# A change to a kernel

A Trainium2 kernel in raw Bass. Each change is traced through the code before it is run; then its result is given, and at the end why.

## The inputs

From the reference program:

~~~python
D_MODEL = 1024
BATCH = 1
SEQ = 256
DEPTH = 1
N_MIXERS = 2
ATT_HEADS = 8
ATT_HEAD_DIM = D_MODEL // ATT_HEADS
MOBA_BLOCK = 256
MOBA_TOPK = 3
MOBA_QUERY_CHUNK = 32
MLSTM_HEADS = 8
MLSTM_DV = D_MODEL // MLSTM_HEADS
MLSTM_DQK = MLSTM_DV // 2
MLSTM_CHUNK = 64
GATE_SOFTCAP = 15.0
D_FF = 4 * D_MODEL
RMS_EPS = 1e-6
N_ATTN_LAYERS = (DEPTH + N_MIXERS - 1) // N_MIXERS
N_MLSTM_LAYERS = DEPTH // N_MIXERS
DEPTH_2 = 2
N_A_LAYERS = DEPTH_2 // 2
N_B_LAYERS = DEPTH_2 - N_A_LAYERS
HGRN_EXPAND = 128
HGRN_HEADS = D_MODEL // HGRN_EXPAND
HGRN_DK = HGRN_EXPAND
HGRN_DV = D_MODEL // HGRN_HEADS
HGRN_D_KEY = HGRN_HEADS * HGRN_DK
HGRN_D_VAL = HGRN_HEADS * HGRN_DV
HGRN_CHUNK = 64
NSA_HEADS = 16
NSA_KV_HEADS = 4
NSA_GROUP = NSA_HEADS // NSA_KV_HEADS
NSA_HEAD_DIM = D_MODEL // NSA_HEADS
NSA_Q_WIDTH = NSA_HEADS * NSA_HEAD_DIM
N_BRANCH = 3
CMP_BLOCK = 32
CMP_STRIDE = 16
CMP_HIDDEN = 256
SEL_BLOCK = 64
N_SELECT = 16
WINDOW = 512
Q_BLOCK = 128
ROPE_THETA = 10000.0
def setup_inputs(seed=0):
    out = dict(first_inputs(seed))
    for name, value in second_inputs(seed + 1).items():
        if name != "x":
            out[name + "_2"] = value
    return out
def setup_inputs(seed=0):
    import zlib
    import numpy as np
    out = dict(_drawn_inputs(seed))
    spreads = {}
    factors = {'ada_b_2': 3.36,
     'norm_mix_2': 8.0,
     'norm_ffn_2': 8.0,
     'hgrn_out_norm_2': 8.0,
     'kv_ada_b_2': 8.0,
     'kv_norm_2': 28.311,
     'nsa_k_norm_2': 28.271,
     'cmp_pos_2': 34.426,
     'nsa_q_norm_2': 28.24}
    for name, (base, spread) in spreads.items():
        noise = np.random.default_rng([zlib.crc32(name.encode()), seed]).standard_normal(out[name].shape)
        drawn = base * np.exp(spread * noise) if base else spread * noise
        out[name] = __import__('jax').numpy.asarray(drawn.astype(out[name].dtype))
    for name, factor in factors.items():
        out[name] = (out[name] * factor).astype(out[name].dtype)
    return out
~~~

## The kernel

This version passes the check below. Parts that the changes do not touch are left out, as marked.

~~~python
from contextlib import ExitStack
import numpy as np
import concourse.bass as bass
from concourse import mybir
F32 = mybir.dt.float32
F32R = mybir.dt.float32r
BF16 = mybir.dt.bfloat16
ALU = mybir.AluOpType
ACT = mybir.ActivationFunctionType
AX = mybir.AxisListType.X
P = 128
T = 256
TT = T // P
D = 1024
KD = D // P
# ... lines 16 to 29 left out
Q_QKV = 0
Q_WO = Q_QKV + N_QKV
Q_FF1 = Q_WO + N_ACC
Q_HIN = Q_FF1 + N_FF1
Q_HOUT = Q_HIN + N_HIN
Q_F2A = Q_HOUT + N_ACC
# ... lines 36 to 48 left out
M_L0, M_L1, M_L2, M_KV, M_L3, M_END = 0, 6, 12, 18, 22, 28
# ... lines 50 to 58 left out
VR = {"mix_pre": 0, "ffn_pre": 8, "mix2": 16, "ffn2": 32, "kvn": 48, "pos": 56}
def constants():
    t = np.arange(P)
    ident = np.eye(P, dtype=np.float32)
    q, k = t[:, None], t[None, :]
    dist = np.concatenate([np.where(k <= q, k - q, NEG), k - (q + P) + 0 * q, np.where(k <= q, k - q, NEG)], 1)
    caus = np.concatenate([np.where(k <= q, 0, NEG), 0.0 * (k + q), np.where(k <= q, 0, NEG)], 1)
    ml = np.zeros((P, NL + 2, P), np.float32)
    mask = np.zeros((P, NL - 1, P // 2), np.float32)
    u, x = t[:, None], t[None, :]
    for i, m in enumerate(LEVELS):
        mid = x // (2 * m) * (2 * m) + m
        second = x >= mid
        ml[:, i] = np.where(second, (u >= mid) & (u <= x), (u > x) & (u < mid))
        if i:
            later = x[:, (x[0] // m) % 2 == 1]
            mask[:, i - 1] = (u // (2 * m) == later // (2 * m)) & (u < later // (2 * m) * (2 * m) + m)
    ml[:, NL] = u > x
    ml[:, NL + 1] = u <= x
    inv = 1.0 / (10000.0 ** (np.arange(0, DN, 2, dtype=np.float32) / np.float32(DN)))
    ang = np.arange(T, dtype=np.float32)[:, None] * inv[None, :].astype(np.float32)
    rope = np.stack([np.cos(ang), np.sin(ang)], 1).astype(np.float32)
    rope = rope.reshape(TT, P, 2 * (DN // 2)).transpose(1, 0, 2).reshape(P, -1)
    tok = np.arange(T).reshape(TT, P).T
    seen = (np.arange(NCMP) * CS + CB - 1)[None, None, :] <= tok[:, :, None]
    cmask = np.concatenate([np.where(seen, 0.0, NEG), np.full((P, TT, 1), NEG)], 2).reshape(P, -1)
    selv = np.zeros((P, 2, 8, 16), np.float32)
    for c in range(NCMP):
        for h in range(NKV):
            for hq in range(NH):
                if hq // NG == h:
                    selv[c * NKV + h, hq // 8, hq % 8, c] = 1
    bm = (t[:, None] // 16 == np.arange(8)[None, :]).astype(np.float32)
    f = lambda a: np.ascontiguousarray(a.reshape(P, -1), dtype=np.float32)
    return {
        "k_small": f(np.concatenate([ident, rope, cmask, seen.any(2), bm], 1)),
        "k_select": f(selv),
        "k_dist": f(np.concatenate([dist, caus], 1)),
        "k_levels": f(np.concatenate([ml.reshape(P, -1), mask.reshape(P, -1)], 1)),
    }
# ... lines 99 to 105 left out
def build(nc, a, out):
    with ExitStack() as ctx:
        def sb(name, shape, dt=F32):
            return ctx.enter_context(nc.sbuf_tensor(name, shape, dt))
        def sem(name):
            return ctx.enter_context(nc.semaphore(name))
        raw = sb("raw", [P, 4, 2048])
        whi = sb("whi", [P, 4, 2048], F32R)
        wlo = sb("wlo", [P, 4, 2048], F32R)
        adaw = sb("adaw", [P, 2, 2048])
        crow = sb("crow", [P, D])
        xhi = sb("xhi", [P, KD, T], F32R)
        xlo = sb("xlo", [P, KD, T], F32R)
        hhi = sb("hhi", [P, 4, T], F32R)
        hlo = sb("hlo", [P, 4, T], F32R)
# ... lines 121 to 128 stand in the diff
        stat = sb("stat", [P, 64])
        ss = stat[:, 0:2]
        rstd = stat[:, 2:4]
# ... lines 132 to 134 left out
        identb = sb("identb", [P, P], BF16)
        causb = sb("causb", [P, 384], BF16)
        AR = 16592
        arena = sb("arena", [P, AR])
        psum = ctx.enter_context(nc.psum_tensor("psum", [P, 8, 512], F32))
# ... lines 140 to 142 left out
        ident = cst("ident")
        def area(lo, *shape):
            n = int(np.prod(shape))
            v = arena[:, lo:lo + n]
            if len(shape) == 1:
                return v
            names = "abcde"[:len(shape)]
            return v.rearrange(f"p ({' '.join(names)}) -> p {' '.join(names)}", **{k: s for k, s in zip(names, shape)})
# ... lines 151 to 158 stand in the diff
        qkv = area(0, TT, 3 * D)
        qkT = area(6144, 2, 512)
        pb1 = area(7936, 2, 384)
# ... lines 162 to 233 left out
        raw_full = [sem(f"raw_full{s}") for s in range(4)]
        hi_ready = [sem(f"hi_ready{s}") for s in range(4)]
        lo_ready = [sem(f"lo_ready{s}") for s in range(4)]
        used = [sem(f"used{s}") for s in range(4)]
        ada_full = [sem(f"ada_full{s}") for s in range(2)]
# ... lines 239 to 246 stand in the diff
        p_sq, p_rstd, p_res = [sem("p_" + s) for s in ("sq", "rstd", "res")]
        evac_a, evac_d = sem("evac_a"), sem("evac_d")
        acc_done, acc_half = sem("acc_done"), sem("acc_half")
        half_hi, half_lo = sem("half_hi"), sem("half_lo")
        act_done, gate_done, h_turned, h_sq, h_hi, h_lo = [sem(s) for s in ("act_done", "gate_done", "h_turned", "h_sq", "h_hi", "h_lo")]
        bg_turned, bg_saved = sem("bg_turned"), sem("bg_saved")
        a_qk, a_qks, a_s, a_m, a_e, a_pt, a_pts, a_o, a_os = [sem("a_" + s) for s in ("qk", "qks", "s", "m", "e", "pt", "pts", "o", "os")]
        t_turned, t_hi, t_x = sem("t_turned"), sem("t_hi"), sem("t_x")
        lev_in, dist_in, bias_ready = sem("lev_in"), sem("dist_in"), sem("bias_ready")
        g_d, g_f = sem("g_d"), sem("g_f")
        r_qk, r_qks, r_e, r_ee, r_z, r_k, r_s, r_am, r_o, r_os = [
            sem("r_" + s) for s in ("qk", "qks", "e", "ee", "z", "k", "s", "am", "o", "os")]
        r_k7, r_c, r_cs = sem("r_k7"), sem("r_c"), sem("r_cs")
        g_hi, g_lo, ml_ready = sem("g_hi"), sem("g_lo"), sem("ml_ready")
        r_ms, r_rs, r_n = sem("r_ms"), sem("r_rs"), sem("r_n")
        nsa_in, norms_in = sem("nsa_in"), sem("norms_in")
        dve, actc, poolc = sem("dve_chain"), sem("act_chain"), sem("pool_chain")
        k_ = {n: sem("k_" + n) for n in ("even", "evens", "wgh", "wgl", "flat", "hid", "hidst", "hidT", "hids", "kc", "kcs", "sq", "rs", "kcd", "kct", "kcts",
                                         "vb", "vbs", "krope", "kT", "kTs", "g", "gts", "gT", "gs", "gm", "qsq", "ksq", "qT", "qTs", "qr0", "qr1", "qrT", "qrTs",
                                         "cs", "cm", "ce", "cp", "cT", "cTs", "co", "cos", "tables", "clear", "free", "mask")}
        w_s, w_m, w_e, w_pt, w_pts, w_o, w_os, w_sum, v_one = [sem("w_" + s) for s in ("s", "m", "e", "pt", "pts", "o", "os", "sum", "one")]
        out_done = sem("out_done")
# ... lines 269 to 295 left out
        def _(sp):
            def free_slot(s, n):
                if isinstance(n, int) and n == Q_CMP + 1:
                    sp.wait_ge(used[s], n)
                elif not isinstance(n, int) or n > 0:
                    wait(sp, hi_ready[s], n)
                    wait(sp, lo_ready[s], n)
            def wide(w, s, n, nb, width=512):
                free_slot(s, n)
                v = w.rearrange("(h kt p) n -> h p kt n", h=2, p=P)[s % 2]
                dst = raw[:, s, 0:4 * width].rearrange("p (k n) -> p k n", k=4)
                sp.dma_start(dst, v[:, :, bass.ds(nb * width, width)]).then_inc(raw_full[s], 32)
            def deep(w, s, n, g, kt=2):
# ... lines 309 to 311 left out
                sp.dma_start(dst, v[:, bass.ds(g * kt, kt), :]).then_inc(raw_full[s], 32)
            def gated(w, s, n, fb):
# ... lines 314 to 316 left out
                sp.dma_start(dst[:, :, 0:256], v[:, :, bass.ds(fb * 256, 256)]).then_inc(raw_full[s], 16)
                sp.dma_start(dst[:, :, 256:512], v[:, :, bass.ds(fb * 256 + FFN, 256)]).then_inc(raw_full[s], 16)
            def pair(w, s, n, c0, c1):
# ... lines 320 to 322 left out
                sp.dma_start(dst[:, :, 0:256], v[:, :, bass.ds(c0, 256)]).then_inc(raw_full[s], 16)
                sp.dma_start(dst[:, :, 256:512], v[:, :, bass.ds(c1, 256)]).then_inc(raw_full[s], 16)
            def ada(w, half, m, nb):
                if not isinstance(m, int) or m > 0:
                    sp.wait_ge(ada_used[half], m)
                dst = adaw[:, half, :].rearrange("p (c k) -> p c k", c=2)
                sp.dma_start(dst, w.rearrange("(c p) k -> p c k", p=P)[:, bass.ds(nb * 4 + 2 * half, 2), :]).then_inc(ada_full[half], 16)
# ... lines 330 to 343 stand in the diff
                    if t < N_QKV:
                        wide(w, s, t + Q_QKV, 2 * t + s // 2)
                    else:
                        deep(a["attn_w_o"][0], s, Q_WO, s)
# ... lines 348 to 435 left out
            for s, n in ((2, Q_KVB), (3, Q_KVB), (0, Q_CMP), (1, Q_CMP)):
                free_slot(s, n)
                j, half = (0, s - 2) if s > 1 else (1, s)
                sp.dma_start(raw[:, s, :].rearrange("p (k n) -> p k n", k=8),
                             a["cmp_w1_2"][j].rearrange("(g k p) n -> g p k n", g=2, p=P)[half]).then_inc(raw_full[s], 32)
# ... lines 441 to 450 left out
            for i in range(TT):
                for f in range(2):
                    c = slice(512 * f, 512 * f + 512)
                    sp.wait_ge(p_res, 10 + 2 * i + f + 1)
                    sp.dma_start(out[0].rearrange("(i p) d -> p i d", p=P)[:, i, c], res[:, i, c]).then_inc(out_done, 16)
            sp.wait_ge(out_done, 64)
        @block.gpsimd
# ... lines 458 to 463 stand in the diff
            def rsqrt(src, dst, tmp, n, mean, done):
                chain(gp.tensor_scalar(tmp, src, mean, EPS, ALU.mult, ALU.add))
                gp.tensor_tensor(dst, tmp, n, ALU.pow).then_inc(done, 1)
            def norm(j, i):
                pool.wait_ge(n_sq, 2 * j + i + 1)
                rsqrt(ss[:, i:i + 1], rstd[:, i:i + 1], stat[:, 40 + i:41 + i], mhalf[:, 0:1], 1.0 / D, n_rstd)
# ... lines 470 to 476 left out
            def pair_rsqrt(p):
                pool.wait_ge(r_ms, 2 * p + 2)
# ... lines 479 to 485 stand in the diff
            for i in range(TT):
                post(0, i)
            norms(1)
            pool.wait_ge(p_res, 2)
            gp.dma_start(gain_b[:], a["norm_ffn_post"][0].partition_broadcast(P)).then_inc(gain_in, 16)
# ... lines 491 to 494 left out
            gp.dma_start(lev, a["k_levels"]).then_inc(lev_in, 16)
            pool.wait_ge(n_x, 12)
            gp.memset(am[0], 0.0)
            gp.memset(am[1], 0.0).then_inc(pool_set, 1)
            pool.wait_ge(ada_used[0], A_HOUT)
            pool.wait_ge(ada_used[1], A_HOUT)
            for n in range(2 * HH):
# ... lines 502 to 510 left out
                if i == 0:
                    gp.tensor_tensor(ke7[h % 2], ee[0][:, NL, :], kT, ALU.mult).then_inc(r_k7, 1)
# ... lines 513 to 546 left out
            for g in range(2):
# ... lines 548 to 550 left out
                for j in range(2):
                    pos = vcol[:, VR["pos"] + 16 * j + 8 * g:VR["pos"] + 16 * j + 8 * g + 8]
# ... lines 553 to 570 left out
            for u in range(UNITS):
# ... lines 572 to 578 left out
                gp.tensor_tensor(o, o, og2[u % 2], ALU.add).then_inc(w_sum, 1)
            norms(5)
        @block.scalar
        def _(act):
            sc = nc.scalar
            chain = Chain(act, actc)
            unsent = [0] * 4
            def split(s, n, width=2048):
                act.wait_ge(raw_full[s], 32 * n + (32 - 32 * unsent[s]))
                if not isinstance(n, int) or n > 0:
                    act.wait_ge(used[s], n)
                if isinstance(n, int) and n == Q_HOUT:
                    act.wait_ge(norms_in, 16)
                    sc.mul(whi[:, s, :], raw[:, s, :], onb).then_inc(hi_ready[s], 1)
                else:
                    sc.copy(whi[:, s, 0:width], raw[:, s, 0:width]).then_inc(hi_ready[s], 1)
            def split_halves(n, u):
                act.wait_ge(raw_full[0], 32 * n + (32 - 32 * unsent[0]))
                act.wait_ge(used[0], n)
                sc.copy(whi[:, 0, 0:1024], raw[:, 0, 0:1024]).then_inc(half_hi, 1)
                sc.copy(whi[:, 0, 1024:2048], raw[:, 0, 1024:2048]).then_inc(hi_ready[0], 1)
            def norm_square(j, i):
                act.wait_ge(p_res, 2 * (j - 1) + i + 1)
# ... lines 602 to 608 stand in the diff
                if i == 0:
                    act.wait_ge(acc_done, k + 1)
                else:
                    act.wait_ge(used[3], ACC_END[k] + 1)
                sc.activation(junk[:, i, :], psum[:, 2 * i:2 * i + 2, :].rearrange("p b n -> p (b n)"), ACT.Square,
                              accum_out=stat[:, 36 + i:37 + i]).then_inc(p_sq, 1)
            def turn_high(k, b):
                act.wait_ge(t_turned, 4 * k + b + 1)
                sc.copy(xhi[:, 2 * b:2 * b + 2, :], psum[:, 4 + b, :].rearrange("p (k t) -> p k t", k=2)).then_inc(t_hi, 1)
            def turn(k):
                for b in range(4):
                    turn_high(k, b)
# ... lines 621 to 642 stand in the diff
                act.wait_ge(x_in[i], 16)
                sc.activation(y[:, i, :], res[:, i, :], ACT.Square, accum_out=ss[:, i:i + 1]).then_inc(n_sq, 1)
# ... lines 645 to 650 stand in the diff
            for h in range(H1):
                ins = sc.mul(slopeb[:, h, :], ident, 2.0 ** -(8.0 * (h + 1) / H1))
            ins.then_inc(bias_ready, 1)
            act.wait_ge(bias_ready, 1)
            def evac_scaled(t, p):
                act.wait_ge(used[2 * p + 1], t + (Q_QKV + 1))
                act.wait_ge(n_rstd, 1)
                sc.mul(qkv[:, 0, bass.ds(t * 1024 + p * 512, 512)], psum[:, 2 * p, :], rstd[:, 0:1]).then_inc(evac_a, 1)
            def qk_scale(h, bank):
# ... lines 660 to 663 left out
                sc.copy(qkT[:, h % 2, T:2 * T], psum[:, bank, T:2 * T]).then_inc(a_qks, 1)
# ... lines 665 to 695 left out
            norm_high(1, 0)
            post(0, 1)
            norm_square(1, 0)
            norm_high(1, 1)
# ... lines 700 to 706 stand in the diff
                for i in range(TT):
                    act.wait_ge(n_rstd, 2 + i + 1)
                    sc.activation(relu[:, i, :], psum[:, (0 if first else 4) + i, :], ACT.Relu, scale=rstd[:, i:i + 1]).then_inc(act_done, 1)
                split(1, t + (Q_FF1 + 1))
                split(2, t + Q_FF1)
                for b in range(2):
# ... lines 713 to 716 left out
                    if last and b == 1:
                        act.wait_ge(used[3], t + Q_FF1)
                    sc.copy(hhi[:, 2 * b:2 * b + 2, :], sq[:, 2 * b:2 * b + 2, :]).then_inc(h_hi, 1)
# ... lines 720 to 801 left out
            act.wait_ge(pool_set, 2)
# ... lines 803 to 821 left out
            def up_starts(q0, k, j):
# ... lines 823 to 825 left out
                norm_high(k, 0)
                norm_high(k, 1)
# ... lines 828 to 834 stand in the diff
                for i in range(TT):
                    sc.activation(sil[:, i, :], psum[:, (0 if first else 4) + i, 0:256], ACT.Silu).then_inc(act_done, 1)
# ... lines 837 to 844 left out
                sc.copy(hhi[:, h0:h0 + 2, :], psum[:, 6, :].rearrange("p (k t) -> p k t", k=2)).then_inc(h_hi, 1)
# ... lines 846 to 856 left out
            sc.copy(wgh[:, :, 0:48], wgs).then_inc(k_["wgh"], 1)
# ... lines 858 to 864 left out
            sc.copy(gT[0:48, :], psum[0:48, 4, 0:T]).then_inc(k_["gts"], 1)
# ... lines 866 to 966 left out
        def _(v):
            ve = nc.vector
            chain = Chain(v, dve)
            def split(s, n, width=2048):
                v.wait_ge(hi_ready[s], n + 1)
                if isinstance(n, int) and n == Q_HOUT:
                    v.wait_ge(norms_in, 16)
                    ve.scalar_tensor_tensor(wlo[:, s, :], raw[:, s, :], onb, whi[:, s, :].bitcast(F32), ALU.mult,
                                            ALU.subtract).then_inc(lo_ready[s], 1)
                else:
                    ve.tensor_tensor(wlo[:, s, 0:width], raw[:, s, 0:width], whi[:, s, 0:width].bitcast(F32),
                                     ALU.subtract).then_inc(lo_ready[s], 1)
            def split_halves(n, u):
                v.wait_ge(half_hi, u)
                ve.tensor_tensor(wlo[:, 0, 0:1024], raw[:, 0, 0:1024], whi[:, 0, 0:1024].bitcast(F32), ALU.subtract).then_inc(half_lo, 1)
                v.wait_ge(hi_ready[0], n + 1)
                ve.tensor_tensor(wlo[:, 0, 1024:2048], raw[:, 0, 1024:2048], whi[:, 0, 1024:2048].bitcast(F32),
                                 ALU.subtract).then_inc(lo_ready[0], 1)
            def ada(m, half):
                v.wait_ge(ada_full[half], 16 * m + 16)
                for j in range(2):
                    w = adaw[:, half, j * D:(j + 1) * D]
                    ins = ve.scalar_tensor_tensor(w, w, 1.0, crow[:], ALU.mult, ALU.mult,
                                                  accum_out=adacol[:, bass.ds(m * 4 + (2 * half + j), 1)])
                ins.then_inc(ada_used[half], 1)
            def mods(key, gain, upto, n=24):
# ... lines 993 to 999 stand in the diff
            def affine_cols(c, gain):
                chain(ve.tensor_copy(sh[:], adacol[:, c:c + 8]))
                chain(ve.scalar_tensor_tensor(gs[:], adacol[:, c + 8:c + 16], 1.0, vcol[:, gain:gain + 8], ALU.add, ALU.mult))
# ... lines 1003 to 1006 left out
            def normed_tile(k, j, i, shift=True):
                affine(k, j, i, 0, shift)
                affine(k, j, i, 1, shift)
# ... lines 1010 to 1016 stand in the diff
                    dst = xf[:, kt, i * P:(i + 1) * P]
                    if shift:
                        ins = ve.tensor_scalar(dst, src, gs[:, kt:kt + 1], sh[:, kt:kt + 1], ALU.mult, ALU.add)
                    else:
                        ins = ve.tensor_scalar(dst, src, gs[:, kt:kt + 1], None, ALU.mult)
                ins.then_inc(n_affine, 1)
            def low(k, i, g):
                v.wait_ge(n_hi, 4 * k + 2 * i + g + 1)
                c = slice(i * P, (i + 1) * P)
                ve.tensor_tensor(xlo[:, 4 * g:4 * g + 4, c], xf[:, 4 * g:4 * g + 4, c],
                                 xhi[:, 4 * g:4 * g + 4, c].bitcast(F32), ALU.subtract).then_inc(n_x, 1)
            def turn_low(k, b):
                v.wait_ge(t_hi, 4 * k + b + 1)
                ve.tensor_tensor(xlo[:, 2 * b:2 * b + 2, :], psum[:, 4 + b, :].rearrange("p (k t) -> p k t", k=2),
                                 xhi[:, 2 * b:2 * b + 2, :].bitcast(F32), ALU.subtract).then_inc(t_x, 1)
# ... lines 1032 to 1034 left out
            def evac(n, p, dst):
                v.wait_ge(used[2 * p + 1], n + 1)
                ve.tensor_copy(dst, psum[:, 2 * p + 1, 0:dst.shape[-1]]).then_inc(evac_d, 1)
            def gained(k, i):
# ... lines 1039 to 1041 left out
                else:
                    v.wait_ge(used[3], ACC_END[k] + 1)
# ... lines 1044 to 1046 left out
            def gated_half(k, i, f, slot=3):
# ... lines 1048 to 1052 left out
                else:
                    v.wait_ge(used[slot], ACC_END[k] + 1)
# ... lines 1055 to 1067 left out
                    added(i, 0, 1)
                    gated_half(k, i, 1)
                    added(i, 1, 2).then_inc(p_res, 1)
# ... lines 1071 to 1086 stand in the diff
            def qkv_step(t, first=False, last=False):
                def evac_scaled(p):
                    v.wait_ge(used[2 * p + 1], t + (Q_QKV + 1))
# ... lines 1090 to 1154 left out
            split(0, Q_FF1)
            split(1, Q_FF1)
            residual(0, 0)
            normed_tile(1, 1, 0, False)
            residual(0, 1)
# ... lines 1160 to 1166 stand in the diff
                    ada(m, 0)
                    ada(m, 1)
                split(1, t + (Q_FF1 + 1))
                if more is not None:
                    ada(more, 0)
                    ada(more, 1)
                split(2, t + Q_FF1)
                for b in range(2):
                    v.wait_ge(h_hi, 2 * t + b + 1)
                    ve.tensor_tensor(hlo[:, 2 * b:2 * b + 2, :], sq[:, 2 * b:2 * b + 2, :],
                                     hhi[:, 2 * b:2 * b + 2, :].bitcast(F32), ALU.subtract).then_inc(h_lo, 1)
# ... lines 1178 to 1236 left out
            def pick(h):
# ... lines 1238 to 1241 left out
                for l, m in enumerate(LEVELS[1:]):
                    src = s2[:, :, 64 + 64 * l:128 + 64 * l].rearrange("p i (j r) -> p i j r", r=m)
# ... lines 1244 to 1285 left out
            def split_one(n, c):
                if c == 0:
                    v.wait_ge(hi_ready[1], n + 1)
                w = slice(1024 * c, 1024 * c + 1024)
                ins = ve.tensor_tensor(wlo[:, 1, w], raw[:, 1, w], whi[:, 1, w].bitcast(F32), ALU.subtract)
                if c == 1:
                    ins.then_inc(lo_ready[1], 1)
            def up_starts(q0, k, j, g, m=None):
# ... lines 1294 to 1302 left out
                normed_tile(k, j, 1)
                gate_save(g, 2)
            up_starts(Q_F2A, 3, 3, 1, A_HOUT)
            def mlp2(t, q0, hb, gb, m=None, first=False, nxt=2048, last=False, end=False):
# ... lines 1307 to 1313 stand in the diff
                    ada(m, 1 if end else 0)
                for i in range(TT):
                    v.wait_ge(act_done, 2 * t + (gb + 16 + i + 1))
# ... lines 1317 to 1330 left out
                ve.tensor_tensor(hlo[:, h0:h0 + 2, :], psum[:, 6, :].rearrange("p (k t) -> p k t", k=2),
                                 hhi[:, h0:h0 + 2, :].bitcast(F32), ALU.subtract).then_inc(h_lo, 1)
# ... lines 1333 to 1510 left out
        def _(pe):
            te = nc.tensor
            def mm(dst, lhsT, rhs, start=True, stop=True, open_=False):
                return te.matmul(dst, lhsT, rhs, start=start, stop=stop, skip_group_check=open_)
            def three(dst, lhi, llo, s, c0, n, start, stop, open_=False):
                wh, wl = whi[:, s, c0:c0 + n], wlo[:, s, c0:c0 + n]
                mm(dst, lhi, wh, start, False, open_)
# ... lines 1518 to 1526 stand in the diff
                x = y if j > 1 else res
                for kt in range(KD):
                    g, q = kt // 4, kt % 4
                    ins = te.transpose(psum[:, 4 + 2 * i + g, q * P:(q + 1) * P], x[:, i, kt * P:(kt + 1) * P], ident)
                    if q == 3:
                        ins.then_inc(n_turned, 1)
            def keep(n, bank):
                for _ in range(n):
                    mm(psum[:, bank, 0:384], identb[:], causb[:])
# ... lines 1536 to 1544 left out
            def item_ready(s, n):
                pe.wait_ge(lo_ready[s], n + 1)
            def project(n, g, width=512, fresh=None, between=None, last=None):
                for p in range(2):
# ... lines 1549 to 1551 left out
                    for half in range(2):
                        s = 2 * p + half
                        item_ready(s, n)
                        for i in range(TT):
                            if fresh is not None and p == 0:
                                pe.wait_ge(n_x, 4 * fresh + 2 * i + half + 1)
# ... lines 1558 to 1562 left out
            def project_part(n, p, half, i, width=512):
                s = 2 * p + half
                for k in range(4):
                    kt = 4 * half + k
                    ins = three(psum[:, 2 * p + i, 0:width], xhi[:, kt, i * P:(i + 1) * P], xlo[:, kt, i * P:(i + 1) * P],
                                s, k * width, width, kt == 0, kt == KD - 1)
                if i == TT - 1:
                    ins.then_inc(used[s], 1)
                return ins
# ... lines 1572 to 1586 left out
            def accumulate(n, turned, gated=None, late=None, next_norm=None, early_high=False, second=None):
# ... lines 1588 to 1629 left out
                for i in range(TT):
                    for f in range(2):
                        for s in (2, 3):
# ... lines 1633 to 1640 left out
                            if i == 1 and f == 1:
                                ins.then_inc(used[s], 1)
                            elif s == 3:
                                ins.then_inc(acc_done if f else acc_half, 1)
            def gate(key, k, bank=4):
                pe.wait_ge(aff_ready, ("order", 0, 1, "kv", 2, 3).index(key))
                wait(pe, bg_saved, k)
                for kt in range(KD):
                    c = LCOL[key] + 16 + kt
                    ins = mm(psum[:, bank + kt // 4, (kt % 4) * P:(kt % 4 + 1) * P], adacol[:, c:c + 1].to_broadcast([P, P]), ident)
                ins.then_inc(bg_turned, 1)
# ... lines 1652 to 1676 stand in the diff
                    for i in range(TT):
                        ins = te.transpose(psum[:, bank, j * T + i * P:j * T + (i + 1) * P],
                                           qkv[:, i, j * D + h * DH1:j * D + (h + 1) * DH1], ident)
                ins.then_inc(a_qk, 1)
            def head_scores(g, bank):
# ... lines 1682 to 1685 left out
                mm(psum[:, bank, P:384], x[:, P:T], x[:, T:2 * T], False, True, True).then_inc(a_s, 1)
# ... lines 1687 to 1756 left out
            def up_halves(n, u):
                for c in range(2):
                    if c == 0:
                        pe.wait_ge(half_lo, u)
                    else:
                        item_ready(0, n)
                    for i in range(TT):
                        for k in (2 * c, 2 * c + 1):
                            ins = three(psum[:, 4 + i, :], xhi[:, k, i * P:(i + 1) * P], xlo[:, k, i * P:(i + 1) * P],
                                        0, k * 512, 512, k == 0, False)
                ins.then_inc(used[0], 1)
# ... lines 1768 to 1772 left out
            def last_down(n, kts, h0=0, slots=(2, 3)):
                for i in range(TT):
                    for f in range(2):
                        for j, s in enumerate(slots):
# ... lines 1777 to 1782 left out
                            if i == 1 and f == 1:
                                ins.then_inc(used[s], 1)
                            elif j == 1:
                                ins.then_inc(acc_done if f else acc_half, 1)
            def down(n, kts, slots=(2, 3)):
                for s in slots:
# ... lines 1789 to 1795 left out
                    ins.then_inc(used[s], 1)
            def hidden1(t):
                pe.wait_ge(act_done, 2 * t + 2)
                for b in range(2):
                    for q in range(2):
                        for i in range(TT):
                            kt = 2 * b + q
# ... lines 1803 to 1809 stand in the diff
            def step1(t, begun=False):
                if not begun:
                    up(t + Q_FF1)
                pe.wait_ge(h_lo, 2 * t)
                down(t + (Q_FF1 - 1), 2)
# ... lines 1815 to 1835 left out
            def exponents(n):
# ... lines 1837 to 1841 left out
                parts = [(0, MLr[:, 0:512]), (512, MLr[:, 512:1024])] if i == 0 else [(0, MLr[:, 0:512]), (512, MLr[:, 512:896]), (896, MLx)]
# ... lines 1843 to 1912 left out
            def mlp2(q0, hb, gb, j, fresh, gated, gates, more=False):
                def step(t, begun=False):
                    if not begun:
                        up(t + q0)
                    pe.wait_ge(h_lo, t + hb)
# ... lines 1918 to 1924 stand in the diff
                open_acc()
                step(1, True)
# ... lines 1927 to 1942 left out
            keep(12, 6)
            for i in range(TT):
                for half in range(2):
                    item_ready(half, Q_NQ)
                    pe.wait_ge(n_x, 16 + 2 * i + half + 1)
# ... lines 1948 to 1954 stand in the diff
                    ins = mm(psum[:, 4, 0:T], w[:, k, :], x[:, k, :], k == 0 and n == 0, k == KD - 1 and n == 2)
            ins.then_inc(k_["g"], 1)
            for i in range(TT):
                for half in range(2):
                    item_ready(2 + half, Q_NQ)
# ... lines 1960 to 1968 left out
            for i in range(TT):
                for half in range(2):
                    item_ready(half, Q_KVA)
                    pe.wait_ge(n_x, 20 + 2 * i + half + 1)
# ... lines 1973 to 1981 left out
            pe.wait_ge(k_["gs"], 1)
# ... lines 1983 to 2134 left out
            def late_ob(b):
                pe.wait_ge(w_sum, 2 * NKV if b == 3 else 2 * NKV - 2)
                pe.wait_ge(w_os, UNITS)
# ... lines 2138 to 2155 stand in the diff
    build(nc, args, out)
    r = run(nc, [arrays], core_ids=[0])
    return r.results[0]["out_0"]
~~~

## The check

Each version is built for the chip and then run in the instruction-level simulator with its race detector on. The run must end, and the outputs must be finite and agree with the reference within bounds. A version can fail by a data race, a semaphore race, a deadlock, NaN or inf, wrong values, a read of memory that it has not written, or a refusal by the build. The simulator fills memory that was never written with NaN and refuses most reads of bytes that still belong to an earlier tile.

## Change 1, to the kernel above

~~~diff
--- before.py
+++ after.py
@@ -121,8 +121,8 @@
         res = sb("res", [P, TT, D])
         gain_b = sb("gain_b", [P, D])
         small = sb("small", [P, SMALL_W])
-        vcol = sb("vcol", [P, 88])
-        bcol = sb("bcol", [P, 4 * M_END])
+        cols = sb("cols", [P, 88 + 4 * M_END])
+        vcol, bcol = cols[:, 0:88], cols[:, 88:88 + 4 * M_END]
         adacol = sb("adacol", [P, 4 * M_END])
         gs = sb("gs", [P, KD])
         sh = sb("sh", [P, KD])
@@ -151,8 +151,6 @@
         y = area(AR - 4096, TT, D)
         xf = area(AR - 2048, KD, T)
         junk = area(8192, TT, D)
-        vrow1 = area(11600, P)
-        vrow2 = area(11728, P)
         dist = area(7936, 768)
         distb = area(11860, 192).bitcast(BF16)
         slopeb = area(7168, 512).bitcast(BF16).rearrange("p (h t) -> p h t", t=P)
@@ -239,8 +237,8 @@
         ada_used = [sem(f"ada_used{s}") for s in range(2)]
         c_in = sem("c_in")
         consts_in, x_in, vec_in = sem("consts_in"), [sem(f"x_in{i}") for i in range(TT)], sem("vec_in")
-        mix_in, mix_turned, gs_ready = sem("mix_in"), sem("mix_turned"), sem("gs_ready")
-        vec_turned, vec_saved, c_ready, pool_set = sem("vec_turned"), sem("vec_saved"), sem("c_ready"), sem("pool_set")
+        xt_in, first_in = [sem(f"xt_in{h}") for h in range(2)], sem("first_in")
+        c_ready, pool_set = sem("c_ready"), sem("pool_set")
         gain_in = sem("gain_in")
         n_sq, n_rstd, n_y, n_turned, n_affine, n_hi, n_x = [sem("n_" + s) for s in ("sq", "rstd", "y", "turned", "affine", "hi", "x")]
         aff_ready = sem("aff_ready")
@@ -330,14 +328,20 @@
             def ada_block(m, half):
                 w, m0 = (a["kv_ada_w_2"], M_KV) if M_KV <= m < M_L3 else (a["ada_w_2"][m // 6 if m < M_KV else 3], 6 * (m // 6) if m < M_KV else M_L3)
                 ada(w, half, m, m - m0)
-            sp.dma_start(small[:], a["k_small"]).then_inc(consts_in, 16)
+            w = a["attn_w_qkv"][0]
+            quarters = w.rearrange("(h c k p) n -> h c p k n", h=2, c=2, p=P)
+            for s in range(2):
+                for c in range(2):
+                    sp.dma_start(raw[:, s, 1024 * c:1024 * c + 1024].rearrange("p (k n) -> p k n", k=2),
+                                 quarters[s][c][:, :, 0:512]).then_inc(raw_full[s] if c else first_in, 32 if c else 16)
+                    if c == 0:
+                        sp.dma_start(xf[:, 4 * s:4 * s + 4, :], a["x_turned"][:, 4 * s:4 * s + 4, :]).then_inc(xt_in[s], 16)
+            wide(w, 2, 0, 1)
             for i in range(TT):
                 sp.dma_start(res[:, i, :], a["x"][0].rearrange("(i p) d -> p i d", p=P)[:, i, :]).then_inc(x_in[i], 16)
-            r = a["norm_mix_pre"].rearrange("l (k p) -> (l k) p", p=P)
-            sp.dma_start(vrow1[0:8, :], r).then_inc(mix_in, 16)
-            w = a["attn_w_qkv"][0]
-            for s in range(4):
-                wide(w, s, 0, s // 2)
+            sp.dma_start(crow[:], a["c_2"][0].partition_broadcast(P)).then_inc(c_in, 16)
+            wide(w, 3, 0, 1)
+            sp.dma_start(small[:], a["k_small"]).then_inc(consts_in, 16)
             sp.dma_start(dist, a["k_dist"]).then_inc(dist_in, 16)
             for t in range(1, N_QKV + 1):
                 for s in range(4):
@@ -458,6 +462,8 @@
         def _(pool):
             gp = nc.gpsimd
             chain = Chain(pool, poolc)
+            gp.memset(identb[:], 1.0)
+            gp.memset(causb[:], 1.0)
             gp.memset(mhalf, -0.5)
             chain(gp.memset(zrow[:], 0.0))
             pool.nop().then_inc(pool_set, 1)
@@ -479,7 +485,6 @@
                 x = [hs4[:, w, :, 2 * p:2 * p + 2] for w in range(3)]
                 rsqrt(x[0], x[1], x[2], mhalf[:, 0:4].rearrange("p (i h) -> p i h", i=TT), 1.0 / DK, r_rs)
             norms(0)
-            gp.dma_start(crow[:], a["c_2"][0].partition_broadcast(P)).then_inc(c_in, 16)
             with nc.allow_non_contiguous_dma(reason="one column"):
                 gp.dma_start(onb, a["hgrn_out_norm_2"][0].rearrange("(p o) -> p o", o=1)).then_inc(norms_in, 16)
             gp.dma_start(gain_b[:], a["norm_mix_post"][0].partition_broadcast(P)).then_inc(gain_in, 16)
@@ -602,7 +607,7 @@
                 sc.activation(y[:, i, :], res[:, i, :], ACT.Square, accum_out=ss[:, i:i + 1]).then_inc(n_sq, 1)
             def norm_high(k, i):
                 for g in range(2):
-                    act.wait_ge(n_affine, 4 * k + 2 * i + g + 1)
+                    act.wait_ge(n_affine, 4 * k + 2 * i + g - 3)
                     c = slice(i * P, (i + 1) * P)
                     sc.copy(xhi[:, 4 * g:4 * g + 4, c], xf[:, 4 * g:4 * g + 4, c]).then_inc(n_hi, 1)
             def post(k, i):
@@ -621,22 +626,24 @@
             def evac(n, p, dst):
                 act.wait_ge(used[2 * p + 1], n + 1)
                 sc.copy(dst, psum[:, 2 * p, 0:dst.shape[-1]]).then_inc(evac_a, 1)
-            for name, src in (("ffn_pre", a["norm_ffn_pre"]), ("mix2", a["norm_mix_2"]), ("ffn2", a["norm_ffn_2"])):
-                r = src.rearrange("l (k p) -> (l k) p", p=P)
-                sc.dma_start(vrow1[VR[name]:VR[name] + r.shape[0], :], r).then_inc(vec_in, 16)
-            sc.dma_start(vrow1[VR["kvn"]:VR["kvn"] + 8, :], a["kv_norm_2"].rearrange("(k p) -> k p", p=P)).then_inc(vec_in, 16)
-            sc.dma_start(vrow1[VR["pos"]:VR["pos"] + 32, :],
-                         a["cmp_pos_2"].rearrange("j (a r) d -> (j a) (r d)", r=2)).then_inc(vec_in, 16)
-            sc.dma_start(vrow2[0:72, :], a["ada_b_2"][0:3].rearrange("l (k p) -> (l k) p", p=P)).then_inc(vec_in, 16)
-            sc.dma_start(vrow2[72:88, :], a["kv_ada_b_2"].rearrange("(k p) -> k p", p=P)).then_inc(vec_in, 16)
-            sc.dma_start(vrow2[88:112, :], a["ada_b_2"][3:4].rearrange("l (k p) -> (l k) p", p=P)).then_inc(vec_in, 16)
-            split(0, Q_QKV)
-            norm_high(0, 0)
-            split(1, Q_QKV)
-            norm_high(0, 1)
-            act.wait_ge(vec_turned, 1)
-            sc.copy(vcol[:], psum[:, 2, 0:88]).then_inc(vec_saved, 1)
-            sc.copy(bcol[:], psum[:, 2, 128:128 + 112]).then_inc(vec_saved, 1)
+            sc.dma_start(cols[:], a["columns"]).then_inc(vec_in, 16)
+            def first_high(g, c):
+                for q in (2 * c, 2 * c + 1):
+                    kt = 4 * g + q
+                    ins = sc.mul(xhi[:, kt, :], xf[:, kt, :], vcol[:, kt:kt + 1])
+                ins.then_inc(n_hi, 1)
+            for s in range(2):
+                act.wait_ge(first_in, 16 * s + 16)
+                sc.copy(whi[:, s, 0:1024], raw[:, s, 0:1024]).then_inc(half_hi, 1)
+                act.wait_ge(vec_in, 16)
+                act.wait_ge(xt_in[s], 16)
+                first_high(s, 0)
+                if s == 0:
+                    first_high(s, 1)
+                act.wait_ge(raw_full[s], 32)
+                sc.copy(whi[:, s, 1024:2048], raw[:, s, 1024:2048]).then_inc(hi_ready[s], 1)
+                if s == 1:
+                    first_high(s, 1)
             for s in (2, 3):
                 split(s, Q_QKV)
             for i in range(TT):
@@ -645,6 +652,7 @@
             act.wait_ge(c_in, 16)
             sc.activation(crow[:], crow[:], ACT.Silu).then_inc(c_ready, 1)
             act.wait_ge(dist_in, 16)
+            act.wait_ge(consts_in, 16)
             sc.copy(distb, dist[:, 0:384])
             sc.copy(causb[:], dist[:, 384:768])
             sc.copy(identb[:], ident)
@@ -700,7 +708,7 @@
             norm_square(1, 1)
             def mlp1(t, first=False, last=False):
                 if first:
-                    split_halves(t + (Q_FF1 + 1), 1)
+                    split_halves(t + (Q_FF1 + 1), 3)
                 else:
                     split(0, t + (Q_FF1 + 1))
                 act.wait_ge(used[1], t + (Q_FF1 + 1))
@@ -828,7 +836,7 @@
             up_starts(Q_F2A, 3, 3)
             def mlp2(t, q0, hb, first=False, nxt=2048, last=False, end=False):
                 if first:
-                    split_halves(t + (q0 + 1), 2 if q0 == Q_F2A else 3)
+                    split_halves(t + (q0 + 1), 4 if q0 == Q_F2A else 5)
                 elif not last:
                     split(0, t + (q0 + 1), nxt)
                 act.wait_ge(used[1], t + (q0 + 1))
@@ -993,7 +1001,7 @@
                 c = LCOL[key]
                 v.wait_ge(ada_used[0], upto)
                 v.wait_ge(ada_used[1], upto)
-                v.wait_ge(vec_saved, 2)
+                v.wait_ge(vec_in, 16)
                 ve.tensor_tensor(adacol[:, c:c + n], adacol[:, c:c + n], bcol[:, c:c + n], ALU.add).then_inc(aff_ready, 1)
                 v.wait_ge(aff_ready, ("order", 0, 1, "kv", 2, 3).index(key))
                 affine_cols(c, gain)
@@ -1010,7 +1018,7 @@
                 low(k, i, 0)
                 low(k, i, 1)
             def affine(k, j, i, g, shift=True):
-                v.wait_ge(n_turned, 4 * j + 2 * i + g + 1)
+                v.wait_ge(n_turned, 4 * j + 2 * i + g - 3)
                 for q in range(4):
                     kt = 4 * g + q
                     src = psum[:, 4 + 2 * i + g, q * P:(q + 1) * P]
@@ -1071,16 +1079,21 @@
             def gate_save(k, bank=4):
                 v.wait_ge(bg_turned, k + 1)
                 ve.tensor_copy(gain_b[:, :], psum[:, bank:bank + 2, :].rearrange("p b n -> p (b n)")).then_inc(bg_saved, 1)
-            v.wait_ge(mix_turned, 1)
-            chain(ve.tensor_copy(gs[:], psum[:, 0, 0:8]))
-            v.nop().then_inc(gs_ready, 1)
-            affine(0, 0, 0, 0, False)
-            affine(0, 0, 0, 1, False)
-            split(0, Q_QKV)
-            low(0, 0, 0)
-            low(0, 0, 1)
-            split(1, Q_QKV)
-            normed_tile(0, 0, 1, False)
+            def first_low(g, c):
+                v.wait_ge(n_hi, 2 * g + c + 1)
+                for q in (2 * c, 2 * c + 1):
+                    kt = 4 * g + q
+                    ins = ve.scalar_tensor_tensor(xlo[:, kt, :], xf[:, kt, :], vcol[:, kt:kt + 1], xhi[:, kt, :].bitcast(F32),
+                                                  ALU.mult, ALU.subtract)
+                ins.then_inc(n_x, 1)
+            for s in range(2):
+                v.wait_ge(half_hi, s + 1)
+                ve.tensor_tensor(wlo[:, s, 0:1024], raw[:, s, 0:1024], whi[:, s, 0:1024].bitcast(F32), ALU.subtract).then_inc(half_lo, 1)
+                first_low(s, 0)
+                v.wait_ge(hi_ready[s], 1)
+                ve.tensor_tensor(wlo[:, s, 1024:2048], raw[:, s, 1024:2048], whi[:, s, 1024:2048].bitcast(F32),
+                                 ALU.subtract).then_inc(lo_ready[s], 1)
+                first_low(s, 1)
             for s in (2, 3):
                 split(s, Q_QKV)
             v.wait_ge(c_ready, 1)
@@ -1160,7 +1173,7 @@
             normed_tile(1, 1, 1, False)
             def mlp1(t, m=None, more=None, first=False):
                 if first:
-                    split_halves(t + (Q_FF1 + 1), 1)
+                    split_halves(t + (Q_FF1 + 1), 3)
                 else:
                     split(0, t + (Q_FF1 + 1))
                 if m is not None:
@@ -1307,7 +1320,7 @@
                 if m is not None and end:
                     ada(m, 0)
                 if first:
-                    split_halves(t + (q0 + 1), 2 if q0 == Q_F2A else 3)
+                    split_halves(t + (q0 + 1), 4 if q0 == Q_F2A else 5)
                 elif not last:
                     split(0, t + (q0 + 1), nxt)
                 if m is not None:
@@ -1518,9 +1531,7 @@
                 mm(dst, lhi, wl, False, False, open_)
                 return mm(dst, llo, wh, False, stop, open_)
             def norm(j, i):
-                if j == 0:
-                    pe.wait_ge(x_in[i], 16)
-                elif j == 1:
+                if j == 1:
                     pe.wait_ge(p_res, i + 1)
                 else:
                     pe.wait_ge(n_y, 2 * (j - 2) + i + 1)
@@ -1652,25 +1663,26 @@
             def open_acc():
                 for b in range(4):
                     mm(psum[:, b, :], zrow[0:1, 0:P], zrow[0:1, :], True, False, True)
-            pe.wait_ge(consts_in, 16)
-            norm(0, 0)
-            pe.wait_ge(mix_in, 16)
-            te.transpose(psum[:, 0, 0:8], vrow1[0:8, :], ident[0:8, 0:8]).then_inc(mix_turned, 1)
-            norm(0, 1)
-            pe.wait_ge(vec_in, 16 * 8)
-            te.transpose(psum[:, 2, 0:88], vrow1[0:88, :], ident[0:88, 0:88])
-            te.transpose(psum[:, 2, 128:240], vrow2[0:112, :], ident[0:112, 0:112]).then_inc(vec_turned, 1)
-            pe.wait_ge(gs_ready, 1)
-            for i in range(TT):
-                for half in range(2):
-                    item_ready(half, Q_QKV)
-                    pe.wait_ge(n_x, 2 * i + half + 1)
-                    project_part(Q_QKV, 0, half, i)
-            pe.wait_ge(vec_saved, 2)
+            pe.wait_ge(pool_set, 1)
+            keep(26, 6)
+            for half in range(2):
+                for c in range(2):
+                    if c == 0:
+                        pe.wait_ge(half_lo, half + 1)
+                    else:
+                        item_ready(half, Q_QKV)
+                    pe.wait_ge(n_x, 2 * half + c + 1)
+                    for i in range(TT):
+                        for k in (2 * c, 2 * c + 1):
+                            kt = 4 * half + k
+                            ins = three(psum[:, i, :], xhi[:, kt, i * P:(i + 1) * P], xlo[:, kt, i * P:(i + 1) * P],
+                                        half, k * 512, 512, kt == 0, kt == KD - 1)
+                ins.then_inc(used[half], 1)
             for half in range(2):
                 item_ready(2 + half, Q_QKV)
                 for i in range(TT):
                     project_part(Q_QKV, 1, half, i)
+            pe.wait_ge(consts_in, 16)
             pe.wait_ge(pool_set, 1)
             def qk_turn(h, bank):
                 for j in range(2):
@@ -1803,7 +1815,7 @@
                             ins = te.transpose(psum[:, 6 + b, q * T + i * P:q * T + (i + 1) * P], relu[:, i, kt * P:(kt + 1) * P], ident)
                     ins.then_inc(h_turned, 1)
             up_tiles(Q_FF1, 1, 1)
-            up_halves(Q_FF1 + 1, 1)
+            up_halves(Q_FF1 + 1, 3)
             hidden1(0)
             up(Q_FF1 + 1, (1,))
             open_acc()
@@ -1918,7 +1930,7 @@
                     down(t + (q0 - 1), 1)
                     mlp2_hidden(t, gb)
                 up_tiles(q0, j, fresh, gated, gates)
-                up_halves(q0 + 1, 2 if more else 3)
+                up_halves(q0 + 1, 4 if more else 5)
                 mlp2_hidden(0, gb)
                 up(q0 + 1, (1,))
                 pe.wait_ge(bg_saved, gates + 1)
@@ -1948,7 +1960,7 @@
                     project_part(Q_NQ, 0, half, i)
                     if i == 0 and half == 0:
                         norm(4, 1)
-            pe.wait_ge(n_affine, 22)
+            pe.wait_ge(n_affine, 18)
             pe.wait_ge(k_["wgl"], 1)
             for k in range(KD):
                 for n, (w, x) in enumerate(((wgh, xhi), (wgh, xlo), (wgl, xhi))):
@@ -2138,18 +2150,26 @@
                 turn_part(b, ob2.rearrange("p i h d -> p i (h d)"))
             accumulate(Q_NOUT, 2, late=late_ob, early_high=True)
             mlp2(Q_F2B, HT_F2B, 2 * N_FF2, 5, 6, 3, 3)
-_INS = ["x", "norm_mix_pre", "norm_mix_post", "norm_ffn_pre", "norm_ffn_post", "w_up", "w_down", "attn_w_qkv", "attn_w_o",
-        "c_2", "ada_w_2", "ada_b_2", "norm_mix_2", "norm_ffn_2", "hgrn_w_in_2", "hgrn_out_norm_2", "hgrn_w_out_2",
-        "kv_ada_w_2", "kv_ada_b_2", "kv_norm_2", "nsa_w_kv_2", "nsa_k_norm_2", "cmp_pos_2", "cmp_w1_2", "cmp_w2_2",
+_INS = ["x", "norm_mix_post", "norm_ffn_post", "w_up", "w_down", "attn_w_qkv", "attn_w_o",
+        "c_2", "ada_w_2", "hgrn_w_in_2", "hgrn_out_norm_2", "hgrn_w_out_2",
+        "kv_ada_w_2", "nsa_w_kv_2", "nsa_k_norm_2", "cmp_w1_2", "cmp_w2_2",
         "nsa_w_q_2", "nsa_q_norm_2", "nsa_w_out_2", "ffn_w_in_2", "ffn_w_out_2"]
 _TURNED = ("ada_w_2", "kv_ada_w_2")
+def laid_out(inputs):
+    ada_b = np.asarray(inputs["ada_b_2"])
+    parts = [np.asarray(inputs[n]).reshape(-1, P) for n in ["norm_mix_pre", "norm_ffn_pre", "norm_mix_2", "norm_ffn_2", "kv_norm_2", "cmp_pos_2"]]
+    parts += [ada_b[0:3].reshape(-1, P), np.asarray(inputs["kv_ada_b_2"]).reshape(-1, P), ada_b[3].reshape(-1, P)]
+    return {
+        "columns": np.ascontiguousarray(np.concatenate(parts, 0).T),
+        "x_turned": np.ascontiguousarray(np.asarray(inputs["x"])[0].T.reshape(KD, P, T).transpose(1, 0, 2)),
+    }
 def kernel(**inputs):
     import concourse.bacc as bacc
     from concourse.bass_utils import run_bass_kernel_spmd as run
     nc = bacc.Bacc("TRN2", target_bir_lowering=False, num_devices=1, dynamic_dma_scratch_size=2048)
     arrays, args = {}, {}
     given = {n: np.ascontiguousarray(np.swapaxes(inputs[n], -1, -2) if n in _TURNED else inputs[n]) for n in _INS}
-    for name, x in {**given, **constants()}.items():
+    for name, x in {**given, **laid_out(inputs), **constants()}.items():
         arrays["in_" + name] = x
         args[name] = nc.dram_tensor("in_" + name, x.shape, mybir.dt.from_np(x.dtype), kind="ExternalInput").ap()
     out = nc.dram_tensor("out_0", (1, T, D), F32, kind="ExternalOutput").ap()
~~~

### Trace

1. Hunks in diff order.
 - `vcol`, `bcol` become slices of one `cols`, 88 + 112 = 200 columns; same bytes.
 - `vrow1`, `vrow2` are dropped from the arena.
 - Semaphores `mix_in`, `mix_turned`, `gs_ready`, `vec_turned`, `vec_saved` go; `xt_in[0..1]` and a single `first_in` come.
 - SP: quarter loads into `raw` slots 0 and 1, `x_turned` into `xf`, `crow` moves to SP, `small` moves later.
 - Pool: memsets of `identb` and `causb` to 1.0; the `crow` DMA is removed.
 - ACT: `norm_high` threshold minus 4; one `columns` DMA; `first_high`; a new wait on `consts_in`; `split_halves` ordinals plus 2.
 - DVE: `mods` waits `vec_in`; `affine` threshold minus 4; `first_low`; ordinals plus 2.
 - PE: `norm` loses j = 0; `keep(26, 6)`; a quarter-by-quarter first projection; `up_halves` ordinals plus 2; `n_affine` 22 becomes 18.
 - Host: `laid_out` and a shorter `_INS`.

2. Are the columns in the right places? `parts` gives mix_pre 8, ffn_pre 8, mix2 16, ffn2 16, kvn 8, pos 32, which are starts 0, 8, 16, 32, 48, 56 as in `VR`, and 88 in all. Then 72 + 16 + 24 = 112, the same rows that `vrow2` held. `x_turned[p, kt, t]` is x[t, kt*128+p], which is the layout of `xf`. Both agree.

3. Do the quarters match `wide`? Row = 512h + 256c + 128k + p lands at column 1024c + 512k + n. `wide` puts kt = 2c + k at 512*kt. They agree. Slots 2 and 3 take `nb` 1, as s // 2 gave before.

4. Do the counts close?
 - `n_hi`: `first_high` runs for (0,0), (0,1), (1,0), (1,1), so 4, as before. `n_x` also reaches 4.
 - `n_turned` and `n_affine` lose 4 each; `4 * j + 2 * i + g - 3` at j = 1, i = 0, g = 0 waits 1, and 22 - 4 = 18.
 - `half_hi` and `half_lo` gain 2, so ordinals 1, 2, 3 become 3, 4, 5 on ACT, DVE and PE alike.
 - `raw_full[s]` gets 32 from the c = 1 quarter alone, and `hi_ready`, `lo_ready` and `used` get 1 each.

5. Can the start deadlock? ACT's order is half_hi 1, n_hi 1, n_hi 2, hi_ready[0], half_hi 2, n_hi 3, hi_ready[1], n_hi 4. DVE waits half_hi 1, n_hi 1, hi_ready[0], n_hi 2, then 2, 3, hi_ready[1], 4. PE waits half_lo 1 with n_x 1, lo_ready[0] with n_x 2, and so on. Each is met by an earlier producer, so no cycle forms.

6. Is `vcol` written before `first_low` on DVE? ACT passes `act.wait_ge(vec_in, 16)` and `act.wait_ge(xt_in[s], 16)` before the multiply that raises `n_hi`, and DVE waits on `n_hi`. That carries the order. In `mods`, `v.wait_ge(vec_in, 16)` is direct, with one DMA on that semaphore.

7. Does `first_in` identify its DMA? SP issues `.then_inc(raw_full[s] if c else first_in, 32 if c else 16)`: the s = 0, c = 0 load adds 16 to `first_in`, and the s = 1, c = 0 load adds another 16 to the same semaphore. Between them SP issues only x_turned half 0, the c = 1 quarter and nothing that waits. ACT's first trip is `act.wait_ge(first_in, 16 * s + 16)` = 16, then `sc.copy(whi[:, 0, 0:1024], raw[:, 0, 0:1024])`. Up to 16 engines each post a +1 and finish independently. The Trainium skill's DMA page says that two DMAs in flight on one semaphore let an early wait pass with the first not fully landed, and that completion is not FIFO per issuing engine. So 10 increments of the first plus 6 of the second meet 16. No line orders the second load's increments after ACT's wait for 16. By contrast `x_in` and `xt_in` have one semaphore per load. This is a semaphore race, and it also leaves that copy's read of `raw` slot 0 unordered with its load.

8. Are the new Pool memsets ordered with other writers of `identb` and `causb`? Pool writes both, chains `zrow`, then raises `pool_set`; PE waits `pool_set` 1 before `keep(26, 6)`, so PE's reads are filled. ACT later runs `sc.copy(causb[:], dist[:, 384:768])` and `sc.copy(identb[:], ident)`. Before these ACT waits on `first_in`, `vec_in`, `xt_in`, `raw_full` 0 to 3, `x_in`, `c_in`, `dist_in`, `consts_in`. All are raised by DMAs that SP or ACT issued with no wait on Pool or PE. The splits of slots 2 and 3 have n = 0, so `used` is not waited on. Nothing puts PE's 26 reads, or Pool's memsets, before ACT's overwrite. That is a data race as well, met later on ACT's stream.

9. Remaining places. Does the new projection mix groups in PSUM? i = 0 uses bank 0 and i = 1 bank 1, start at kt = 0 and stop at kt = 7, so each bank has one group. `keep` writes bank 6 only, with a fresh start each time. `xf` spans 14544 to 16592 and `y` 12496 to 14544, so ACT's Square into `y` misses the loaded x. `ident` is not read by PE until `pe.wait_ge(consts_in, 16)`, and ACT has its own wait.

10. Weighing: counts, layouts and order of values hold, so finite correct values would follow on a lucky schedule. Two ordering faults stand. The `first_in` wait for 16 with two loads in flight is met first, at ACT's first copy; the unordered overwrite of `identb` and `causb` comes after slots 2 and 3, `x_in` and `c_in`. The forecast is a failure by a semaphore race, with the data race as the alternative should loads of one queue be taken as completing in order.

Verdict before the run: it fails with a semaphore race (chance of passing: 7 in 100).

### Result

The version failed with a semaphore race.

~~~text
SemaphoreRace: Activation (I-943) waits for semaphore $127 first_in >= 16, which can be met by SP (I-52) (incremented it to 16) and also by SP (I-55) (incremented it to 32): on hardware the wait may pass after either.
~~~

## Trying a fix

Step 7 found this fault: SP I-52 and I-55 are the two `c == 0` loads on `first_in`, reaching 16 and 32, and Activation I-943 is the first wait. Each load needs its own semaphore. The patch also orders step 8's overwrites of `causb` and `identb`.

~~~diff
--- before.py
+++ after.py
@@ -238,5 +238,5 @@
         c_in = sem("c_in")
         consts_in, x_in, vec_in = sem("consts_in"), [sem(f"x_in{i}") for i in range(TT)], sem("vec_in")
-        xt_in, first_in = [sem(f"xt_in{h}") for h in range(2)], sem("first_in")
+        xt_in, first_in = [sem(f"xt_in{h}") for h in range(2)], [sem(f"first_in{h}") for h in range(2)]
         c_ready, pool_set = sem("c_ready"), sem("pool_set")
         gain_in = sem("gain_in")
@@ -334,5 +334,5 @@
                 for c in range(2):
                     sp.dma_start(raw[:, s, 1024 * c:1024 * c + 1024].rearrange("p (k n) -> p k n", k=2),
-                                 quarters[s][c][:, :, 0:512]).then_inc(raw_full[s] if c else first_in, 32 if c else 16)
+                                 quarters[s][c][:, :, 0:512]).then_inc(raw_full[s] if c else first_in[s], 32 if c else 16)
                     if c == 0:
                         sp.dma_start(xf[:, 4 * s:4 * s + 4, :], a["x_turned"][:, 4 * s:4 * s + 4, :]).then_inc(xt_in[s], 16)
@@ -634,5 +634,5 @@
                 ins.then_inc(n_hi, 1)
             for s in range(2):
-                act.wait_ge(first_in, 16 * s + 16)
+                act.wait_ge(first_in[s], 16)
                 sc.copy(whi[:, s, 0:1024], raw[:, s, 0:1024]).then_inc(half_hi, 1)
                 act.wait_ge(vec_in, 16)
@@ -655,4 +655,5 @@
             act.wait_ge(consts_in, 16)
             sc.copy(distb, dist[:, 0:384])
+            act.wait_ge(used[0], 1)
             sc.copy(causb[:], dist[:, 384:768])
             sc.copy(identb[:], ident)
~~~

Each `first_in[s]` now receives one load, so 16 has one meaning. PE raises `used[0]` after `keep(26, 6)`, which itself follows Pool's memsets through `pool_set`, so ACT's overwrites come after both. PE needs only values that ACT and DVE produced earlier, so the new wait closes no cycle. One more semaphore is used, still fewer than before the change. A further ordering fault in left-out lines is the remaining risk; a pass is likely. Chance of passing: 84 in 100.

The patched version passed the check.

The pass confirms that one semaphore per quarter clears the race. The patch cures that fault; the `used[0]` wait, which no run tested alone, orders the copies after PE's first half projection, later than the end of `keep(26, 6)`, and gives up that overlap. The forecast's "needs only values that ACT and DVE produced" is false: PE also waits for Pool's `pool_set`. The patched version was not run on a chip.

## Why change 1 failed

The rule is on the Trainium skill's DMA page: each participating engine posts its own +1, so two DMAs in flight on one semaphore can fill each other's count. Before the change each slot's first load was one `wide` on its own `raw_full[s]`, and no Pool memset of `identb` or `causb` was printed.

A chip can be harmed: ACT's first copy could read stale parts of `raw` slot 0, and the page reports stale partitions seen on trn2 from such sharing.

The trace in hindsight. Step 7 decided it. The result bears it out and settles the alternative that step 10 left open, that loads of one queue be taken as completing in order.

It does not show step 8's second fault, ACT overwriting `identb` and `causb` unordered with PE's `keep(26, 6)`, since the check stopped at the semaphore. The printed code supports that fault, and the patched version does not have it: `act.wait_ge(used[0], 1)` puts those overwrites after a PE matmul that follows the `keep` matmuls in program order, and these follow `pool_set`. A version with only the semaphores split was not run.

To carry over. When a change makes several DMA loads share one semaphore, check whether the later load's increments are ordered after the wait for the earlier load's 16, or after the earlier load's own increments; if neither holds, that wait does not prove the earlier load landed.
